# A change to a kernel

A Trainium2 kernel in raw Bass. Each change is traced through the code before it is run; then its result is given, and at the end why.

## The inputs

From the reference program:

~~~python
D_MODEL = 1024
BATCH = 1
SEQ = 512
DEPTH = 2
HEAD_DIM = 64
N_GROUP_HEADS = 4
GROUP_WIDTH = N_GROUP_HEADS * HEAD_DIM
N_MIXERS = 4
MIX_WIDTH = N_MIXERS * GROUP_WIDTH
ROPE_THETA = 500000.0
ROPE_FRACTION = 4
RMS_EPS = 1e-6
MOBA_BLOCK = 256
MOBA_TOPK = 3
MOBA_Q_CHUNK = 16
RWKV_DECAY_LORA = 64
RWKV_A_LORA = 64
RWKV_GATE_LORA = 128
RWKV_LN_EPS = 64e-5
RWKV_SPLITS = [GROUP_WIDTH, RWKV_DECAY_LORA, GROUP_WIDTH, GROUP_WIDTH, RWKV_A_LORA, RWKV_GATE_LORA]
RWKV_WIDTH = sum(RWKV_SPLITS)
SGU_CHUNK = 128
DIFF_QK_DIM = HEAD_DIM // 2
DIFF_Q_BLOCK = 128
DIFF_SUBLN_EPS = 1e-5
A_COLS = 3 * GROUP_WIDTH
B_COLS = RWKV_WIDTH
C_COLS = 2 * GROUP_WIDTH
D_COLS = 3 * GROUP_WIDTH
IN_WIDTH = A_COLS + B_COLS + C_COLS + D_COLS
N_EXPERT_GROUPS = 4
EXPERTS_PER_GROUP = 8
N_EXPERTS = N_EXPERT_GROUPS * EXPERTS_PER_GROUP
EXPERT_TOPK = 2
EXPERT_FF = D_MODEL // 2
MOE_ROW_BLOCK = 128
kernel_name = 'hybrid_moba_rwkv7_sgu_diffattn_hmoe'
~~~

The reference program's inputs, by name, type and shape:

~~~text
x: float32 [1, 512, 1024]
norm1_g: float32 [2, 1024]
w_in: float32 [2, 1024, 3072]
rwkv_mu: float32 [2, 1024]
rwkv_w0: float32 [2, 256]
rwkv_w2: float32 [2, 64, 256]
rwkv_a0: float32 [2, 256]
rwkv_a2: float32 [2, 64, 256]
rwkv_g2: float32 [2, 128, 256]
rwkv_kk: float32 [2, 256]
rwkv_ka: float32 [2, 256]
rwkv_rk: float32 [2, 4, 64]
rwkv_ln_g: float32 [2, 256]
rwkv_ln_b: float32 [2, 256]
sgu_ln_g: float32 [2, 256]
sgu_ln_b: float32 [2, 256]
sgu_w: float32 [2, 4, 128, 128]
sgu_b: float32 [2, 4, 128]
diff_lq1: float32 [2, 32]
diff_lk1: float32 [2, 32]
diff_lq2: float32 [2, 32]
diff_lk2: float32 [2, 32]
diff_subln_g: float32 [2, 64]
w_out: float32 [2, 1024, 1024]
norm2_g: float32 [2, 1024]
router_group_w: float32 [2, 1024, 4]
router_group_b: float32 [2, 4]
router_expert_w: float32 [2, 1024, 32]
router_expert_b: float32 [2, 32]
moe_w_gate: float32 [2, 32, 1024, 512]
moe_w_up: float32 [2, 32, 1024, 512]
moe_w_down: float32 [2, 32, 512, 1024]
final_g: float32 [1024]
~~~

## The kernel

This version passes the check below. Parts that the changes do not touch are left out, as marked.

~~~python
import math
from contextlib import ExitStack
import concourse.bass as bass
from concourse import mybir
import numpy as np
F32 = mybir.dt.float32
I32 = mybir.dt.int32
U8 = mybir.dt.uint8
ALU = mybir.AluOpType
ACT = mybir.ActivationFunctionType
AX = mybir.AxisListType
P = 128
SEQ, D, DEPTH = 512, 1024, 2
NT = SEQ // P
KD = D // P
HEADS, HD, GW = 4, 64, 256
NE, GROUPS, EPG, FF = 32, 4, 8, 512
KF = FF // P
CAP = 64
NOV = (2 * SEQ - NE) // CAP
# ... lines 21 to 27 stand in the diff
RMS_EPS, SUBLN_EPS, LN_EPS, RWKV_LN_EPS = 1e-6, 1e-5, 1e-5, 64e-5
LOG_DECAY = -math.exp(-0.5)
UNITS_PER_STEP = [1] * 7 + [1] * 4 + [2, 1, 1, 4] + [1] * 3 + [1] * 12 + [2, 0]
LATE_STEPS = [4, 1, 1, 1, 1, 1, 1, 1, 2, 2, 2]
LB = 16
# ... lines 33 to 40 left out
CF, NCF = layout([("ident", P), ("causal", P), ("unit", 4 * P), ("head", P), ("ones", P),
# ... lines 42 to 45 left out
PR, NPR = layout([("sgug", GW), ("sgub", GW), ("subln", HD), ("lq1", 32), ("lk1", 32), ("lq2", 32),
                  ("lk2", 32), ("lam", 1), ("oml", 1), ("rb", NR)])
def build(nc, x, w_in, w_out, pcol, prow, w2a2, g2, sguT, router, norm2_g, w_gate, w_up, w_down,
          final_g, cf, cm, out):
    ctx, of_layer = ExitStack(), ExitStack()
    with ctx:
        def sb(name, n, dt=F32):
            return ctx.enter_context(nc.sbuf_tensor(name, [P, n], dt))
        def view(t, lo, n, pat=None, **kw):
            v = t[:, lo:lo + n]
            return v.rearrange(pat, **kw) if pat else v
        sems = []
        def sem(name):
            sems.append(of_layer.enter_context(nc.semaphore(name)))
            return sems[-1]
        X = sb("X", NT * D)
        XNTb = sb("XNT", KD * SEQ)
        RING = sb("RING", 6 * 4096)
        TOK = sb("TOK", 4 * 2048)
        XSb = sb("XS", 8 * SEQ)
        SC = sb("SCAN", 4096)
# ... lines 67 to 69 left out
        PRs = sb("PROW", NPR)
        OMU = sb("OMU", 8)
        OKA = sb("OKA", 2)
        RT = sb("ROUTER", KD * NR)
        SM = sb("SMALL", 300)
        WT = sb("WT", 8)
        TABLE = sb("TABLE", 2 * NBLK)
        OVI = sb("OVI", NOV + 1, I32)
        IOTA = sb("IOTA", CAP)
        SOLVE = sb("SOLVE", 3 * LB * LB)
        PSALL = ctx.enter_context(nc.psum_tensor("banks", [P, 8 * BN], F32))
        PS = [PSALL[:, i * BN:(i + 1) * BN] for i in range(8)]
        def cst(name):
            lo, n = CF[name]
# ... lines 84 to 86 left out
        def pr(name):
            lo, n = PR[name]
            return PRs[:, lo:lo + n]
        X3 = X[:, :].rearrange("p (i d) -> p i d", i=NT)
        XNT = XNTb[:, :].rearrange("p (k t) -> p k t", k=KD)
# ... lines 92 to 94 left out
        SLOT = [RING[:, s * 4096:(s + 1) * 4096] for s in range(6)]
# ... lines 96 to 116 left out
        XS = XSb[:, :].rearrange("p (g t) -> p g t", g=8)
        AR = view(SC, 0, 2048, "p (c m w t) -> p c m w t", c=2, m=4, w=2)
        BT = view(SC, 2048, 1024, "p (c t) -> p c t", c=2)
        KT = view(SC, 3072, 1024, "p (c t) -> p c t", c=2)
        FINAL = view(TOK, 4096, D)
        ZERO = view(TOK, 4096, D)
# ... lines 123 to 128 stand in the diff
        HS = view(XSb, 2048, 256)
        HID = view(XSb, 2304, 256)
        HIDJ = view(XSb, 2304, 256, "p (q j) -> p j q", j=2)
        HT = view(XSb, 2560, 256, "p (j s) -> p j s", j=2)
# ... lines 133 to 148 stand in the diff
        def small(n):
            lo = small_at[0]
            small_at[0] += n
            assert small_at[0] <= 300
            return SM[:, lo:lo + n]
        ss1, rs1, ss2, rs2 = small(4), small(4), small(4), small(4)
        epend, enbeg, carry = small(8), small(8), small(8)
        nmx, sums, rsum = small(48), small(48), small(48)
        lamt, lamv = small(4), small(1)
        bnv, bns, srs = small(8), small(24), small(4)
        dss = small(16)
# ... lines 160 to 173 stand in the diff
        wu_v = w_up.rearrange("l e (p k) f -> (l e) p (k f)", p=P)
        wd_v = w_down.rearrange("l e (f p j) d -> (l e) p f (j d)", p=P, j=2)
        row_in = ctx.enter_context(nc.semaphore("row_in"))
        const_in = ctx.enter_context(nc.semaphore("const_in"))
        row_named = ctx.enter_context(nc.semaphore("row_named"))
        x_in = ctx.enter_context(nc.semaphore("x_in"))
# ... lines 180 to 187 stand in the diff
            def _(sp):
                xv = x.rearrange("b (i p) d -> p (b i) d", p=P)
                sp.dma_start(X3[:, 0:2, :], xv[:, 0:2, :]).then_inc(x_in, 16)
                sp.dma_start(X3[:, 2:4, :], xv[:, 2:4, :]).then_inc(row_in, 16)
                sp.dma_start(CFs[:, :], cf).then_inc(const_in, 16)
                sp.dma_start(SLOT[5][:, 0:14 * P], cm).then_inc(const_in, 16)
# ... lines 194 to 225 left out
        slot_full = [sem(f"slot_full{s}") for s in range(6)]
# ... lines 227 to 232 left out
        vec, gp, root_in, root_out = sem("vec"), sem("gp"), sem("root_in"), sem("root_out")
# ... lines 234 to 237 left out
        for m in "AD":
            mix[m] = {n: sem(f"{n}{m}") for n in (
# ... lines 240 to 243 left out
        mixed_done, mt_ps, mt_a, mt_v = sem("mixed_done"), sem("mt_ps"), sem("mt_a"), sem("mt_v")
        res_ps, res_added = sem("res_ps"), sem("res_added")
        n2_squares, n2_turned, n2_copied_a, n2_copied_v = (
            sem("n2_squares"), sem("n2_turned"), sem("n2_copied_a"), sem("n2_copied_v"))
        logits, exp_in, exp_done, chosen, ranks, routed = sem("logits"), sem("exp_in"), sem("exp_done"), sem("chosen"), sem("ranks"), sem("routed")
        xt_ps, xt_copied = sem("xt_ps"), sem("xt_copied")
        gate_ps, up_ps, gated, hidden = sem("gate_ps"), sem("up_ps"), sem("gated"), sem("hidden")
# ... lines 251 to 262 stand in the diff
                + [("t", (b, i)) for b in range(1, 4) for i in range(NT)])
        LATE = PROJ.index(("t", (1, 1)))
        bank_of = [g % 8 if g < LATE else (0, 5)[g % 2] for g in range(len(PROJ))]
        def mixer_steps():
            steps = ([("P", q) for q in range(4)] + ["T"] + [("V", n) for n in range(3)] + [("L", n) for n in range(1, 4)] + [(part, ch) for ch in range(4) for part in "ZBS"]
# ... lines 268 to 290 left out
        full0 = (3, 3, 2, 0, 0, 0)
        def ring(e, m):
            q = 3 * e + m
            return (q + 2) % 6 if q < 6 else (q + 4) % 6
        MT_OF = {0: 0, 1: 1, 4: 2, 5: 3, 6: 4, 7: 5}
        unit_of = [(i, h) for i in range(NT) for h in range(HEADS)]
        with nc.Fori(0, DEPTH) as layer:
            with nc.Block() as block:
                @block.sync
                def _(sp):
                    one = bass.ds(layer, 1)
                    sp.dma_start(PCs[:, :], pcol[one].rearrange("a p n -> p (a n)")).then_inc(pcol_in, 16)
                    for n in range(6):
                        if n >= 3:
                            sp.wait_ge(proj_ps, BLOCK_USED[n - 3])
# ... lines 306 to 316 stand in the diff
                                         (W2A2, w2a2[one].rearrange("a p n -> p (a n)")),
                                         (G2, g2[one].rearrange("a p n -> p (a n)")),
                                         (SGT, sguT[one].rearrange("a p h t -> p (a h) t")),
                                         (RT[:, :], router[one].rearrange("a p n -> p (a n)")),
                                         (G2K, norm2_g[one, :].rearrange("a (p k) -> (a p) k", k=KD))):
                            sp.dma_start(dst, src).then_inc(params_in, 16)
                        sp.wait_ge(table_blank, 2)
                        sp.dma_start(table_s, TABLE[0:CAP, :]).then_inc(table_reset, 16)
                    def move_blocks(m):
# ... lines 326 to 328 left out
                        for b in range(NB):
                            sp.dma_start(inv_u[:, b].rearrange("u r c -> r u c"), UB[at[b], :, at[b]]).then_inc(s["blocks"], 16)
# ... lines 331 to 343 left out
                    def load(e, m, dst, full):
                        src = (wg_v, wu_v, wd_v)[m][bass.ds(layer * NE + e, 1)]
                        if m < 2:
                            sp.dma_start(dst, src.rearrange("a p n -> p (a n)")).then_inc(full, 16)
                        else:
                            sp.dma_start(dst.rearrange("p (f n) -> p f n", f=2),
                                         src.rearrange("a p f n -> p (a f) n")).then_inc(full, 16)
# ... lines 351 to 371 left out
                    sp.wait_ge(gate_ps, 1)
                    fill(3, 1)
                    sp.wait_ge(up_ps, 1)
                    fill(3, 2)
                    sp.wait_ge(y2_ps, 1)
                    fill(4, 0)
                    sp.wait_ge(gate_ps, 2)
                    fill(4, 1)
                    sp.wait_ge(up_ps, 2)
                    fill(4, 2)
                    sp.wait_ge(y2_ps, 2)
                    fill(5, 0)
                    sp.wait_ge(up_ps, 4)
# ... lines 385 to 391 stand in the diff
                            load(e, 0, SLOT[ring(4 + h, 0)], slot_full[ring(4 + h, 0)])
                            sp.wait_ge(up_ps, e - 1)
# ... lines 394 to 415 stand in the diff
                def _(pe):
                    mm, tr = nc.tensor.matmul, nc.tensor.transpose
                    ident = cst("ident")
# ... lines 419 to 424 left out
                    def project(g):
                        kind, a = PROJ[g]
                        bank = PS[bank_of[g]]
# ... lines 428 to 582 left out
                    def attn(m, u):
# ... lines 584 to 595 left out
                        if u < 16:
                            i, h = unit_of[u]
                            w = (i + 1) * P
                            for a in range(nm):
# ... lines 600 to 602 left out
                                if m == "A":
                                    rows = slice((h % 2) * 64, (h % 2) * 64 + 64)
                                else:
                                    rows = slice((h % 2) * 64 + a * 32, (h % 2) * 64 + a * 32 + 32)
# ... lines 607 to 681 left out
                    before_me = CFs[:, CF["unit"][0]:CF["unit"][0] + P]
                    for b in range(NT):
# ... lines 684 to 712 stand in the diff
                        for j in range(2):
                            last = tr(PS[4][:, j * P:(j + 1) * P], HIDJ[:, j, :], ident)
                        last.then_inc(done, 1)
                    def down(w):
                        w = w.rearrange("p (k d) -> p k d", k=KF)
                        for k in range(KF):
                            f, j = divmod(k, 2)
                            for n in range(2):
                                last = mm(PS[5][n * CAP:(n + 1) * CAP, :], HT[:, j, f * CAP:(f + 1) * CAP], w[:, k, n * BN:(n + 1) * BN],
                                          start=(k == 0), stop=(k == KF - 1))
                        return last
                    def first_weights(e, m):
                        slot = ring(e, m)
                        pe.wait_ge(slot_full[slot], 16 * (full0[slot] + 1 + (e == 3)))
                        return SLOT[slot]
                    def weights(i, h, m):
                        slot = ring(4 + h, m)
                        pe.wait_ge(slot_full[slot], 16 * (i + full0[slot] + (h == 1 and m >= 1)))
                        return SLOT[slot]
                    def extra(x):
                        pe.wait_ge(extra_full[x], 16)
# ... lines 734 to 801 stand in the diff
                    ac = nc.scalar.activation
                    roots = [0]
                    def root(t):
                        roots[0] += 1
                        act.wait_ge(root_in, roots[0])
                        ac(t, t, ACT.Sqrt).then_inc(root_out, 1)
                    act.wait_ge(pcol_in, 16)
                    act.wait_ge(n1_scaled, 4)
                    for k in range(0, KD, 2):
                        act.wait_ge(n1_turned, k + 1)
                        ac(XNT[:, k, :], PS[k][:, :], ACT.Copy, scale=pc("g1", k)).then_inc(n1_copied_a, 1)
# ... lines 813 to 887 left out
                    def attn(m, u):
                        s, nm = mix[m], 2 if m == "D" else 1
                        if u == 0:
                            scale = float(HD) ** -0.5 if m == "A" else 32.0 ** -0.5
# ... lines 892 to 917 left out
                    def copy_x(i):
                        act.wait_ge(n2_squares, i + 1)
                        act.wait_ge(n2_turned, i + 1)
                        ac(X2T[:, i, 0:4, :].rearrange("p k t -> p (k t)"), PS[2 * (i % 2)][:, :], ACT.Copy).then_inc(n2_copied_a, 1)
                    for i in range(NT):
# ... lines 923 to 925 left out
                        ac(X2T[:, i, :, :].rearrange("p k t -> p (k t)"), X3[:, i, :], ACT.Square, accum_out=ss2[:, i:i + 1]).then_inc(n2_squares, 1)
                        if i == NT - 1:
                            copy_x(i)
                        root(rs2[:, i:i + 1])
                    act.wait_ge(exp_in, 1)
# ... lines 931 to 950 stand in the diff
                    root(rs1)
                @block.vector
                def _(dve):
                    V = nc.vector
                    count, roots = [0], [0]
                    def link(ins):
                        count[0] += 1
                        ins.then_inc(vec, 1)
                        dve.wait_ge(vec, count[0])
                    def root(out, ss, scale, eps):
                        V.tensor_scalar(out, ss, scale, eps, ALU.mult, ALU.add).then_inc(root_in, 1)
# ... lines 962 to 1189 left out
                    rv = lambda lo, n: RW[:, lo:lo + n]
# ... lines 1191 to 1222 left out
                    W2 = WT[:, :].rearrange("p (i j) -> p i j", j=2)
# ... lines 1224 to 1256 left out
                    for j, o in enumerate((rv(396, 128), rv(164, 128))):
                        link(V.tensor_tensor(o, o, rv(0, 128), ALU.mult))
                        link(V.tensor_reduce(SPOT[:, 4 * j:4 * j + 4], o.rearrange("p (i e) -> p i e", i=NT), AX.X, ALU.add))
                    near = 1.5 * 2.0 ** 29
# ... lines 1261 to 1282 stand in the diff
                        else:
# ... lines 1284 to 1295 stand in the diff
                        dve.wait_ge(gated, e + 1)
                        dve.wait_ge(up_ps, e + 1)
# ... lines 1298 to 1345 stand in the diff
                        ins = V.scalar_tensor_tensor(X3[:, i, :], YG[n], WTK[:, n:n + 1], X3[:, i, :], ALU.mult, ALU.add)
                        ins.then_inc(combined, 1)
# ... lines 1348 to 1351 left out
                def _(pool):
                    G = nc.gpsimd
                    done = [0]
                    def link(ins):
                        done[0] += 1
                        ins.then_inc(gp, 1)
                        pool.wait_ge(gp, done[0])
# ... lines 1359 to 1381 left out
                    for buf in (DB, EB):
                        G.tensor_copy(buf, eye).then_inc(mix["D"]["eye"], 1)
                    pool.wait_ge(row_named, 4)
                    pool.wait_ge(slots_zeroed, 16 * ZEROING)
                    pool.wait_ge(table_reset, 16)
                    pool.wait_ge(routed, 1)
# ... lines 1388 to 1394 stand in the diff
                    for half in range(2):
                        pool.dma_start(TABLE[half * CAP:(half + 1) * CAP, :], table_s).then_inc(table_in, 16)
                    pool.wait_ge(table_in, 32 * (layer + 1))
                    pool.sem_inc(pe_passed, 1)
# ... lines 1399 to 1404 left out
                    def gather_rows(i):
                        pool.indirect_dma_start(XR, None, xd[:, :], bass.IndirectOffsetOnAxis(ap=XROW[:, i:i + 1], axis=0),
                                                bounds_check=SEQ - 1, oob_is_err=False).then_inc(rows_full, 16)
# ... lines 1408 to 1411 left out
                    for e in range(NE):
                        i, h = divmod(e, 2)
                        if h == 1 and i + 2 < NE // 2:
                            pool.wait_ge(xt_ps, i + 1)
                            gather_rows(i + 2)
# ... lines 1417 to 1427 stand in the diff
                    for n in range(8):
                        i, j = divmod(n, 2)
                        pool.dma_start(YG[n], yd[j * SEQ + i * P:j * SEQ + (i + 1) * P, :]).then_inc(gathered[i // 2], 16)
            lo, hi = min(s.num for s in sems), max(s.num for s in sems)
            nc.all_engine_barrier(sems_to_clear=range(lo, hi + 1))
        of_layer.close()
        fin_done, fin_out = (ctx.enter_context(nc.semaphore(n)) for n in ("fin_done", "fin_out"))
# ... lines 1435 to 1447 left out
def constants():
    t = np.arange(P)
    cf = np.zeros((P, NCF), np.float32)
    def put(name, a):
        lo, n = CF[name]
        cf[:, lo:lo + n] = a
    before, upto = t[:, None] < t[None, :], t[:, None] <= t[None, :]
# ... lines 1455 to 1476 left out
def kernel(x, norm1_g, w_in, rwkv_mu, rwkv_w0, rwkv_w2, rwkv_a0, rwkv_a2, rwkv_g2, rwkv_kk, rwkv_ka, rwkv_rk,
# ... lines 1478 to 1484 left out
    wd0, k0 = b0 + 256, b0 + 320
# ... lines 1486 to 1490 left out
    blocks = [sum(tiles[:4], []), sum(tiles[4:], []), rng(0, 512), rng(512, 256) + rng(d0 + 512, 256),
              rng(c0, 512), rng(d0, 512)]
    def slots(w, cols):
# ... lines 1494 to 1522 left out
~~~

## The check

Each version is built for the chip and then run in the instruction-level simulator with its race detector on. The run must end, and the outputs must be finite and agree with the reference within bounds. A version can fail by a data race, a semaphore race, a deadlock, NaN or inf, wrong values, a read of memory that it has not written, or a refusal by the build. The simulator fills memory that was never written with NaN and refuses most reads of bytes that still belong to an earlier tile.

## Change 1, to the kernel above

~~~diff
--- before.py
+++ after.py
@@ -21,7 +21,8 @@
 NBLK = 48
 NOWHERE = 4096.0
 ZB_N = 4
-ZEROING = -(-NOV // ZB_N) + 2 * SEQ // CAP // ZB_N
+ZEROING = 2 * SEQ // CAP // ZB_N
+OV_PAIR = 9
 NR = GROUPS + NE
 BN = 512
 NEG = -1.0e30
@@ -123,6 +124,7 @@
         SOLVE_U, SOLVE_E, SOLVE_D = (view(SOLVE, i * LB * LB, LB * LB, "p (r c) -> p r c", r=LB)[0:8 * NB] for i in range(3))
         SOLVE_T = view(SOLVE, 2 * LB * LB, LB * LB)[0:8 * NB]
         EXTRA = [SC[:, :], XNTb[:, :], TOK[:, 0:4096], TOK[:, 4096:8192]]
+        OVER = [TOK[:, 0:4096], TOK[:, 4096:8192], SC[:, :]]
         X2T = view(XSb, 0, 4096, "p (i k t) -> p i k t", i=NT, k=KD)
         XR = view(XSb, 0, 1024)
         XT = view(XSb, 1024, KD * P, "p (k s) -> p k s", k=KD)
@@ -133,16 +135,21 @@
         YS = [view(XSb, 2816 + b * 512, 512) for b in range(2)]
         YG = [view(XNTb, n * 1024, 1024) for n in range(4)] + [view(SC, n * 1024, 1024) for n in range(4)]
         RW = view(XSb, 0, 768)
-        FIRST = [view(XSb, lo, BN) for lo in (3328, 2048)]
+        FIRST = view(XSb, 3328, BN)
         HOT = view(XSb, 2816, NT * P, "p (i s) -> p i s", i=NT)
-        AT, OVAT = (view(SOLVE, lo, 8).bitcast(I32) for lo in (704, 712))
+        AT = view(SOLVE, 704, 8).bitcast(I32)
         XROW = view(SOLVE, 720, NE // 2).bitcast(I32)
         YROW = view(SOLVE, 736, NE).bitcast(I32)
         PICKS = view(SOLVE, 0, (NT + 2) * NE)
         SHARE_T = view(SOLVE, 192, 512)
-        SHARE_A = view(XSb, 3840, 256, "p (i s) -> p i s", i=NT)
-        SHARE_B = view(XSb, 2304, 256, "p (i s) -> p i s", i=NT)
-        SHARE = view(XSb, 2816, 512, "p (i h s) -> p i h s", i=NT, h=2)
+        EQ_A = view(XSb, 3840, 256, "p (i s) -> p i s", i=NT)
+        EQ_B = view(RT, 0, 256, "p (i s) -> p i s", i=NT)
+        OV_PICK = view(XSb, 2048, 256, "p (i s) -> p i s", i=NT)
+        SHARE = view(XSb, 2304, 512, "p (i h s) -> p i h s", i=NT, h=2)
+        XT_OV = view(XSb, 2304, 512, "p (k s) -> p k s", k=KD)
+        XR_OV = view(PRs, 0, BN)
+        Y_OV = view(PRs, 0, BN)
+        OV_SUM = view(XNTb, 0, 4096, "p (i d) -> p i d", i=NT)
         FAR = view(XSb, 3840, NE)
         BLK = TABLE[:, :].rearrange("p (e w) -> p e w", w=2)
         small_at = [0]
@@ -160,14 +167,12 @@
         lane, upper = small(1), small(1)
         TAG = small(16).rearrange("p (n w) -> p n w", w=2)
         G2K, SPOT, WTK = small(KD), small(8), small(8)
-        hot2, rs_ov = small(8), small(1)
+        hot2 = small(8)
         inv_u, inv_d, inv_e = (nc.dram_tensor(f"inv_{n}", (8, NB, LB, LB), F32).ap() for n in "ude")
         xd = nc.dram_tensor("x_rows", (SEQ, D), F32).ap()
-        xov = nc.dram_tensor("x_over", (NOV * CAP, D), F32).ap()
         yd = nc.dram_tensor("y_rows", (2 * SEQ, D), F32).ap()
         table = nc.dram_tensor("slot_table", (CAP * NBLK, 2), F32).ap()
         table_s = table.rearrange("(s e) w -> s (e w)", e=NBLK)
-        xov_e = xov.rearrange("(e s) d -> e s d", s=CAP)
         yd_e = yd.rearrange("(e s) d -> e s d", s=CAP)
         y_halves = yd.rearrange("r (n d) -> (r n) d", n=2)
         wg_v = w_gate.rearrange("l e (p k) f -> (l e) p (k f)", p=P)
@@ -180,8 +185,8 @@
         first_norm = ctx.enter_context(nc.semaphore("first_norm"))
         slots_zeroed = ctx.enter_context(nc.semaphore("slots_zeroed"))
         y2_stored = [ctx.enter_context(nc.semaphore(f"y2_stored{h}")) for h in range(2)]
-        scattered, table_in, rows_full, over_sent = (
-            ctx.enter_context(nc.semaphore(n)) for n in ("scattered", "table_in", "rows_full", "over_sent"))
+        scattered, table_in, rows_full = (
+            ctx.enter_context(nc.semaphore(n)) for n in ("scattered", "table_in", "rows_full"))
         gathered = [ctx.enter_context(nc.semaphore(f"gathered{i}")) for i in range(2)]
         with nc.Block() as block:
             @block.sync
@@ -251,12 +256,11 @@
         ht_ps, ht_copied = sem("ht_ps"), sem("ht_copied")
         pe_passed = sem("pe_passed")
         y2_ps, y2_copied = sem("y2_ps"), sem("y2_copied")
-        ov_out, ov_share, ov_copied, ov_sum, ov_added = (
-            sem("ov_out"), sem("ov_share"), sem("ov_copied"), sem("ov_sum"), sem("ov_added"))
+        ov_in, ov_used, ov_made, ov_ps, ov_gated, ov_copied, ov_added = (
+            sem("ov_in"), sem("ov_used"), sem("ov_made"), sem("ov_ps"), sem("ov_gated"), sem("ov_copied"), sem("ov_added"))
         extra_full = [sem(f"extra_full{m}") for m in range(4)]
         combined = sem("combined")
         first_hot, picked, pick_copied = sem("first_hot"), sem("picked"), sem("pick_copied")
-        over_in = sem("over_in")
         lam_rt, sgu_done = sem("lam_rt"), sem("sgu_done")
         PROJ = ([("b", g) for g in range(8)] + [("t", (0, 0))] + [("l", n) for n in range(6)]
                 + [("n", c) for c in range(2)] + [("t", (0, i)) for i in range(1, NT)]
@@ -306,11 +310,9 @@
                         sp.dma_start(SLOT[n % 3], w_in[one, n].rearrange("a p n -> p (a n)")).then_inc(slot_full[n % 3], 16)
                         if n == 2:
                             with sp.If(layer < 1):
-                                for rows, blocks in ((xov_e, NOV), (yd_e, 2 * SEQ // CAP)):
-                                    for e in range(0, blocks, ZB_N):
-                                        k = min(ZB_N, blocks - e)
-                                        sp.dma_start(rows[e:e + k, :, :].rearrange("e s d -> s e d"),
-                                                     ZERO[0:CAP, None, :].to_broadcast([CAP, k, D])).then_inc(slots_zeroed, 16)
+                                for e in range(0, 2 * SEQ // CAP, ZB_N):
+                                    sp.dma_start(yd_e[e:e + ZB_N, :, :].rearrange("e s d -> s e d"),
+                                                 ZERO[0:CAP, None, :].to_broadcast([CAP, ZB_N, D])).then_inc(slots_zeroed, 16)
                         if n > 0:
                             continue
                         for dst, src in ((PRs[:, :], prow[one, :].to_broadcast([P, NPR])),
@@ -385,7 +387,7 @@
                     fill(5, 1)
                     sp.wait_ge(y2_ps, 4)
                     fill(5, 2)
-                    with sp.Fori(3, NE // 2) as i:
+                    def fill_pair(i):
                         for h in range(2):
                             e = 2 * i + h
                             sp.wait_ge(gate_ps, e - 1)
@@ -394,22 +396,18 @@
                             load(e, 1, SLOT[ring(4 + h, 1)], slot_full[ring(4 + h, 1)])
                             sp.wait_ge(y2_ps, e - 1)
                             load(e, 2, SLOT[ring(4 + h, 2)], slot_full[ring(4 + h, 2)])
-                    sp.wait_ge(routed, 3)
+                    with sp.Fori(3, OV_PAIR) as i:
+                        fill_pair(i)
+                    sp.wait_ge(routed, 2)
                     nov = sp.value_load(OVI[0:1, NOV:NOV + 1], min_val=0, max_val=NOV)
                     with sp.If(nov > 0):
                         with sp.Fori(0, nov) as j:
                             e = sp.value_load(OVI[0:1, bass.ds(j, 1)], min_val=0, max_val=NE - 1)
-                            sp.wait_ge(xt_ps, NE // 2 - 1)
-                            sp.wait_ge(over_sent, 128 * (layer + 1))
-                            sp.dma_start(XR[0:CAP, :], xov_e[bass.ds(j, 1)].rearrange("a s d -> s (a d)")).then_inc(over_in, 16)
-                            sp.wait_ge(gate_ps, NE - 1)
-                            load(e, 0, SLOT[ring(4, 0)], slot_full[ring(4, 0)])
-                            sp.wait_ge(up_ps, NE - 1)
-                            load(e, 1, SLOT[ring(4, 1)], slot_full[ring(4, 1)])
-                            sp.wait_ge(y2_ps, NE - 1)
-                            load(e, 2, SLOT[ring(4, 2)], slot_full[ring(4, 2)])
-                            sp.wait_ge(ov_out, j + 1)
-                            sp.sem_inc(pe_passed, 1)
+                            sp.wait_ge(ov_used, j + 1)
+                            for m in range(3):
+                                load(e, m, OVER[m], ov_in)
+                    with sp.Fori(OV_PAIR, NE // 2) as i:
+                        fill_pair(i)
                     sp.wait_ge(gate_ps, NE)
                     sp.dma_start(FINAL, final_g.rearrange("(a n) -> a n", a=1).to_broadcast([P, D])).then_inc(row_in, 16)
                 @block.tensor
@@ -684,29 +682,30 @@
                         lo = b + 1 if b else 0
                         mm(PS[2][:, lo * NE:(NT + 1) * NE], cst("ones"), PICKS[:, (lo - b) * NE:(NT + 1 - b) * NE], start=(b == 0), stop=False)
                     mm(PS[2][:, 0:(NT + 1) * NE], before_me, PICKS[:, NE:], start=False, stop=True).then_inc(ranks, 1)
-                    def pick_rows():
-                        for half in range(2):
-                            for i in range(NT):
-                                last = mm(PS[6 + half][:, :], HOT[:, i, :], X3[:, i, half * BN:(half + 1) * BN],
+                    def pick_rows(e):
+                        for i in range(NT):
+                            for n in range(2):
+                                last = mm(PS[6][n * CAP:(n + 1) * CAP, :], HOT[:, i, e * CAP:(e + 1) * CAP], X3[:, i, n * BN:(n + 1) * BN],
                                           start=(i == 0), stop=(i == NT - 1))
-                            last.then_inc(picked, 1)
-                        pe.wait_ge(pick_copied, 2)
-                        for half in range(2):
-                            part = FIRST[half].rearrange("s (p k) -> s p k", k=KD)
-                            for k in range(KD):
-                                last = mm(PS[k // 4][half * CAP:(half + 1) * CAP, (k % 4) * P:(k % 4 + 1) * P], part[:, :, k], ident,
-                                          start=True, stop=True)
+                        last.then_inc(picked, 1)
+                    def turn_picked(e):
+                        pe.wait_ge(pick_copied, e + 1)
+                        halves = FIRST.rearrange("r (p k) -> r p k", k=KD)
+                        for k in range(KD):
+                            for n in range(2):
+                                part = slice(n * CAP, (n + 1) * CAP)
+                                last = mm(PS[e][part, k * CAP:(k + 1) * CAP], halves[part, :, k], ident[part, part], start=True, stop=True)
                         last.then_inc(picked, 1)
                     def turn_rows(n, done):
                         rows = XR[0:n, :].rearrange("s (p k) -> s p k", k=KD)
                         for k in range(KD):
                             last = tr(PS[k // 4][:, (k % 4) * P:(k % 4) * P + n], rows[:, :, k], ident[0:n, 0:n])
                         last.then_inc(done, 1)
-                    def gate_or_up(w, bank, h):
+                    def gate_or_up(w, bank, rows):
                         w = w.rearrange("p (k n) -> p k n", k=KD)
                         for k in range(KD):
                             for f in range(2):
-                                last = mm(bank[f * CAP:(f + 1) * CAP, 0:256], XT[:, k, h * CAP:(h + 1) * CAP], w[:, k, f * 256:(f + 1) * 256],
+                                last = mm(bank[f * CAP:(f + 1) * CAP, 0:256], rows[:, k, :], w[:, k, f * 256:(f + 1) * 256],
                                           start=(k == 0), stop=(k == KD - 1))
                         return last
                     def turn_hidden(done):
@@ -734,68 +733,89 @@
                         return EXTRA[x]
                     def expert(i, h, of, last=False):
                         e = 2 * i + h
-                        if h == 0:
-                            pe.wait_ge(xt_copied, i + 1)
-                        gate_or_up(of(0), PS[2], h).then_inc(gate_ps, 1)
-                        gate_or_up(of(1), PS[3], h).then_inc(up_ps, 1)
+                        early = e if isinstance(e, int) else NE
+                        if h == 0 or early == 1:
+                            pe.wait_ge(xt_copied, i + 2 if early else 1)
+                        gate_or_up(of(0), PS[2], XT[:, :, h * CAP:(h + 1) * CAP]).then_inc(gate_ps, 1)
+                        gate_or_up(of(1), PS[3], XT[:, :, h * CAP:(h + 1) * CAP]).then_inc(up_ps, 1)
                         if h == 1 and not last:
                             pe.wait_ge(rows_full, 8 * (NE - 2) * layer + 16 * (i + 1))
                             pe.sem_inc(pe_passed, 1)
                             turn_rows(P, xt_ps)
+                        if early == 0:
+                            pick_rows(1)
                         pe.wait_ge(hidden, e + 1)
                         turn_hidden(ht_ps)
+                        if early == 0:
+                            turn_picked(1)
                         pe.wait_ge(y2_copied, e + 1)
                         pe.wait_ge(ht_copied, e + 1)
                         down(of(2)).then_inc(y2_ps, 1)
                     pe.wait_ge(first_hot, 1)
-                    pick_rows()
+                    pick_rows(0)
+                    turn_picked(0)
                     for h in range(2):
                         expert(0, h, lambda m: first_weights(h, m))
                     expert(1, 0, extra)
                     expert(1, 1, lambda m: first_weights(3, m) if m else extra(3))
-                    with pe.Fori(2, NE // 2 - 1) as i:
+                    def overflow(j):
+                        pe.wait_ge(ov_made, 7 * j + 7)
+                        pe.sem_inc(pe_passed, 1)
+                        for i in range(NT):
+                            for n in range(2):
+                                last = mm(PS[6][n * CAP:(n + 1) * CAP, :], OV_PICK[:, i, :], X3[:, i, n * BN:(n + 1) * BN],
+                                          start=(i == 0), stop=(i == NT - 1))
+                        last.then_inc(ov_ps, 1)
+                        for i in range(NT):
+                            last = tr(PS[7][:, i * P:(i + 1) * P], SHARE[:, i].rearrange("p h s -> p (h s)"), ident)
+                        last.then_inc(ov_ps, 1)
+                        pe.wait_ge(ov_copied, 6 * j + 1)
+                        pe.sem_inc(pe_passed, 1)
+                        halves = XR_OV.rearrange("r (p k) -> r p k", k=KD)
+                        for k in range(KD):
+                            for n in range(2):
+                                part = slice(n * CAP, (n + 1) * CAP)
+                                last = mm(PS[0][part, k * CAP:(k + 1) * CAP], halves[part, :, k], ident[part, part], start=True, stop=True)
+                        last.then_inc(ov_ps, 1)
+                        pe.wait_ge(ov_in, 48 * (j + 1))
+                        pe.sem_inc(pe_passed, 1)
+                        pe.wait_ge(ov_copied, 6 * j + 3)
+                        pe.sem_inc(pe_passed, 1)
+                        gate_or_up(OVER[0], PS[2], XT_OV).then_inc(ov_ps, 1)
+                        gate_or_up(OVER[1], PS[3], XT_OV).then_inc(ov_ps, 1)
+                        pe.wait_ge(ov_copied, 6 * j + 4)
+                        pe.sem_inc(pe_passed, 1)
+                        turn_hidden(ov_ps)
+                        pe.wait_ge(ov_copied, 6 * j + 5)
+                        pe.sem_inc(pe_passed, 1)
+                        down(OVER[2]).then_inc(ov_ps, 1)
+                        pe.wait_ge(ov_copied, 6 * j + 6)
+                        pe.sem_inc(ov_used, 1)
+                        for r in range(8):
+                            i, n = divmod(r, 2)
+                            if r >= 4:
+                                pe.wait_ge(ov_added, 8 * j + r - 2)
+                                pe.sem_inc(pe_passed, 1)
+                            part = slice(n * CAP, (n + 1) * CAP)
+                            mm(PS[(7, 0, 1, 6)[r % 4]][:, :], SHARE_T[part, i * P:(i + 1) * P], Y_OV[part, :],
+                               start=True, stop=True).then_inc(ov_ps, 1)
+                        pe.wait_ge(ov_added, 8 * j + 9)
+                        pe.sem_inc(pe_passed, 1)
+                    pe.wait_ge(ht_copied, 4)
+                    pe.sem_inc(ov_used, 1)
+                    with pe.Fori(2, OV_PAIR) as i:
+                        expert(i, 0, lambda m: weights(i, 0, m))
+                        expert(i, 1, lambda m: weights(i, 1, m))
+                    nov = pe.value_load(OVI[0:1, NOV:NOV + 1], min_val=0, max_val=NOV)
+                    with pe.If(nov > 0):
+                        with pe.Fori(0, nov) as j:
+                            overflow(j)
+                    pe.nop()
+                    with pe.Fori(OV_PAIR, NE // 2 - 1) as i:
                         expert(i, 0, lambda m: weights(i, 0, m))
                         expert(i, 1, lambda m: weights(i, 1, m))
                     expert(NE // 2 - 1, 0, lambda m: weights(NE // 2 - 1, 0, m))
                     expert(NE // 2 - 1, 1, lambda m: weights(NE // 2 - 1, 1, m), last=True)
-                    nov = pe.value_load(OVI[0:1, NOV:NOV + 1], min_val=0, max_val=NOV)
-                    with pe.If(nov > 0):
-                        with pe.Fori(0, nov) as j:
-                            pe.wait_ge(over_in, 16 * (j + 1))
-                            pe.sem_inc(pe_passed, 1)
-                            turn_rows(CAP, xt_ps)
-                            pe.wait_ge(xt_copied, NE // 2 + 1 + j)
-                            def again(m):
-                                slot = ring(4, m)
-                                pe.wait_ge(slot_full[slot], 16 * (j + full0[slot] + 16))
-                                return SLOT[slot]
-                            gate_or_up(again(0), PS[2], 0).then_inc(gate_ps, 1)
-                            gate_or_up(again(1), PS[3], 0).then_inc(up_ps, 1)
-                            pe.wait_ge(hidden, NE + 1 + j)
-                            pe.sem_inc(pe_passed, 1)
-                            turn_hidden(ht_ps)
-                            pe.wait_ge(y2_copied, NE + 1)
-                            pe.wait_ge(ht_copied, NE + 1 + j)
-                            down(again(2)).then_inc(y2_ps, 1)
-                            pe.wait_ge(ov_share, 8 * j + 8)
-                            pe.sem_inc(pe_passed, 1)
-                            for i in range(NT):
-                                last = tr(PS[6][:, i * P:(i + 1) * P], SHARE[:, i].rearrange("p h s -> p (h s)"), ident)
-                            last.then_inc(ov_sum, 1)
-                            pe.wait_ge(ov_copied, j + 1)
-                            pe.sem_inc(pe_passed, 1)
-                            pe.wait_ge(ov_out, j + 1)
-                            pe.sem_inc(pe_passed, 1)
-                            for r in range(8):
-                                i, n = divmod(r, 2)
-                                if r >= 4:
-                                    pe.wait_ge(ov_added, 8 * j + r - 3)
-                                    pe.sem_inc(pe_passed, 1)
-                                rows = slice(n * CAP, (n + 1) * CAP)
-                                mm(PS[(7, 0, 1, 6)[r % 4]][:, :], SHARE_T[rows, i * P:(i + 1) * P], YS[0][rows, :],
-                                   start=True, stop=True).then_inc(ov_sum, 1)
-                            pe.wait_ge(ov_added, 8 * j + 8)
-                            pe.sem_inc(pe_passed, 1)
                     pe.nop()
                 @block.scalar
                 def _(act):
@@ -931,20 +951,25 @@
                     ac(RW[:, 640:640 + 16], RW[:, 640:640 + 16], ACT.Exp).then_inc(exp_done, 1)
                     act.wait_ge(exp_in, 2)
                     ac(RW[:, 656:660], RW[:, 656:660], ACT.Exp).then_inc(exp_done, 1)
-                    act.wait_ge(picked, 1)
-                    ac(FIRST[0], PS[6][:, :], ACT.Copy).then_inc(pick_copied, 1)
-                    for e in range(NE):
-                        if e == 2:
-                            act.wait_ge(table_in, 32 * (layer + 1))
-                        act.wait_ge(gate_ps, e + 1)
-                        ac(HS, PS[2][:, 0:256], ACT.Silu, scale=BLK[:, e, 1:2] if e >= 2 else 1.0).then_inc(gated, 1)
+                    def copy_picked(e):
+                        act.wait_ge(picked, 2 * e + 1)
+                        ac(FIRST, PS[6][:, :], ACT.Copy).then_inc(pick_copied, 1)
+                    copy_picked(0)
+                    def gates(first, last):
+                        for e in range(first, last):
+                            if e == 2:
+                                act.wait_ge(table_in, 32 * (layer + 1))
+                            act.wait_ge(gate_ps, e + 1)
+                            ac(HS, PS[2][:, 0:256], ACT.Silu, scale=BLK[:, e, 1:2] if e >= 2 else 1.0).then_inc(gated, 1)
+                            if e == 0:
+                                copy_picked(1)
+                    gates(0, 2 * OV_PAIR)
                     nov = act.value_load(OVI[0:1, NOV:NOV + 1], min_val=0, max_val=NOV)
                     with act.If(nov > 0):
                         with act.Fori(0, nov) as j:
-                            act.wait_ge(ov_share, 8 * j + 1)
-                            act.sem_inc(pe_passed, 1)
-                            act.wait_ge(gate_ps, NE + 1 + j)
-                            ac(HS, PS[2][:, 0:256], ACT.Silu, scale=rs_ov).then_inc(gated, 1)
+                            act.wait_ge(ov_ps, 15 * j + 4)
+                            ac(HS, PS[2][:, 0:256], ACT.Silu).then_inc(ov_gated, 1)
+                    gates(2 * OV_PAIR, NE)
                     for i in range(NT):
                         act.wait_ge(combined, 2 * i + 2)
                         ac(XNTb[:, i * D:(i + 1) * D], X3[:, i, :], ACT.Square, accum_out=ss1[:, i:i + 1]).then_inc(n1_squares, 1)
@@ -1261,22 +1286,24 @@
                     link(V.tensor_scalar(rv(144, 8), SPOT, -31.5, near, ALU.add, ALU.add))
                     link(V.tensor_scalar(rv(144, 8), rv(144, 8), -near, (CAP * NBLK - 1.0) / CAP, ALU.add, ALU.mult))
                     V.scalar_tensor_tensor(AT[:, :], SPOT, float(NBLK), rv(144, 8), ALU.mult, ALU.subtract).then_inc(routed, 1)
-                    link(V.tensor_scalar(rv(152, 8), SPOT, NE * CAP - 0.5, 2.0 * NOWHERE, ALU.is_lt, ALU.mult))
-                    V.scalar_tensor_tensor(OVAT[:, :], SPOT, -float(NE * CAP), rv(152, 8), ALU.add, ALU.add).then_inc(routed, 1)
+                    def copy_rows():
+                        return V.tensor_tensor(XT, PSALL[:, 0:2 * BN].rearrange("p (k s) -> p k s", k=KD), G2K[:, :, None].to_broadcast([P, KD, P]),
+                                               ALU.mult)
+                    def copy_picked(e):
+                        dve.wait_ge(picked, 2 * e + 2)
+                        V.tensor_tensor(XT[:, :, e * CAP:(e + 1) * CAP], PS[e][:, :].rearrange("p (k s) -> p k s", k=KD),
+                                        G2K[:, :, None].to_broadcast([P, KD, CAP]), ALU.mult).then_inc(xt_copied, 1)
+                    copy_picked(0)
                     spot_ij = SPOT.rearrange("p (j i) -> p i j", j=2)
                     link(V.scalar_tensor_tensor(WTK.rearrange("p (i j) -> p i j", j=2), spot_ij, NE * CAP - 0.5, W2, ALU.is_lt, ALU.mult))
                     link(V.tensor_scalar(SPOT, SPOT, -float(NE * CAP), None, ALU.add))
-                    cmp = XSb[:, 1024:1024 + NOV * NE].rearrange("p (b e) -> p b e", b=NOV)
+                    cmp = XSb[:, 2304:2304 + NOV * NE].rearrange("p (b e) -> p b e", b=NOV)
                     link(V.tensor_tensor(cmp, ends[:, None, :].to_broadcast([P, NOV, NE]),
                                          cst("blocks")[:, :, None].to_broadcast([P, NOV, NE]), ALU.is_le))
                     link(V.tensor_reduce(rv(620, NOV), cmp, AX.X, ALU.add))
                     link(V.tensor_copy(OVI[:, 0:NOV], rv(620, NOV)))
                     link(V.tensor_copy(OVI[:, NOV:NOV + 1], ends[:, NE - 1:NE]))
                     dve.sem_inc(routed, 1)
-                    def copy_rows(k0, k1, n):
-                        k = k1 - k0
-                        return V.tensor_tensor(XT[:, k0:k1, 0:n], PSALL[:, k0 * P:k1 * P].rearrange("p (k s) -> p k s", k=k)[:, :, 0:n],
-                                               G2K[:, k0:k1, None].to_broadcast([P, k, n]), ALU.mult)
                     def hide(done, rs=None):
                         if rs is None:
                             V.tensor_tensor(HID, HS, PS[3][:, 0:256], ALU.mult).then_inc(done, 1)
@@ -1284,12 +1311,8 @@
                             V.scalar_tensor_tensor(HID, PS[3][:, 0:256], rs, HS, ALU.mult, ALU.mult).then_inc(done, 1)
                     def copy_hidden(done):
                         V.tensor_copy(HT.rearrange("p j s -> p (j s)"), PS[4][:, 0:256]).then_inc(done, 1)
-                    dve.wait_ge(picked, 2)
-                    V.tensor_copy(FIRST[1], PS[7][:, :]).then_inc(pick_copied, 1)
-                    dve.wait_ge(picked, 3)
-                    copy_rows(0, 8, P).then_inc(xt_copied, 1)
                     dve.sem_inc(y2_copied, 1)
-                    for e in range(NE):
+                    def finish_expert(e):
                         i, h = divmod(e, 2)
                         if e == 2:
                             dve.wait_ge(table_in, 32 * (layer + 1))
@@ -1298,48 +1321,63 @@
                         hide(hidden, BLK[:, e, 1:2] if e >= 2 else None)
                         dve.wait_ge(ht_ps, e + 1)
                         copy_hidden(ht_copied)
+                        if e == 0:
+                            copy_picked(1)
                         if h == 1 and e < NE - 1:
                             dve.wait_ge(xt_ps, i + 1)
-                            copy_rows(0, 8, P).then_inc(xt_copied, 1)
+                            copy_rows().then_inc(xt_copied, 1)
                         dve.wait_ge(y2_ps, e + 1)
                         if i:
                             dve.wait_ge(y2_stored[h], 8 * NE * layer + 16 * i)
                         V.tensor_copy(YS[h], PS[5][:, :]).then_inc(y2_copied, 1)
+                    for e in range(2 * OV_PAIR):
+                        finish_expert(e)
                     nov = dve.value_load(OVI[0:1, NOV:NOV + 1], min_val=0, max_val=NOV)
                     with dve.If(nov > 0):
+                        V.memset(OV_SUM, 0.0).then_inc(ov_added, 1)
                         with dve.Fori(0, nov) as j:
-                            dve.wait_ge(y2_stored[0], 8 * NE * (layer + 1))
-                            dve.sem_inc(pe_passed, 1)
                             shape = [P, NT, CAP]
-                            V.tensor_copy(rs_ov, BLK[:, bass.ds(NE + j, 1), 1]).then_inc(ov_share, 1)
-                            V.tensor_tensor(SHARE_A, IOTA[:, None, :].to_broadcast(shape), SPOT[:, 0:4, None].to_broadcast(shape), ALU.is_equal).then_inc(ov_share, 1)
-                            dve.wait_ge(ov_share, 8 * j + 2)
-                            V.tensor_tensor(SHARE_A, SHARE_A, W2[:, :, 0:1].to_broadcast(shape), ALU.mult).then_inc(ov_share, 1)
-                            dve.wait_ge(ov_share, 8 * j + 3)
-                            V.tensor_tensor(SHARE_B, IOTA[:, None, :].to_broadcast(shape), SPOT[:, 4:8, None].to_broadcast(shape), ALU.is_equal).then_inc(ov_share, 1)
-                            dve.wait_ge(ov_share, 8 * j + 4)
-                            V.tensor_tensor(SHARE_B, SHARE_B, W2[:, :, 1:2].to_broadcast(shape), ALU.mult).then_inc(ov_share, 1)
-                            dve.wait_ge(ov_share, 8 * j + 5)
-                            V.tensor_tensor(SHARE_A, SHARE_A, SHARE_B, ALU.add).then_inc(ov_share, 1)
-                            dve.wait_ge(ov_share, 8 * j + 6)
-                            V.tensor_copy(SHARE, SHARE_A[:, :, None, :].to_broadcast([P, NT, 2, CAP])).then_inc(ov_share, 1)
-                            V.tensor_scalar(SPOT, SPOT, -float(CAP), None, ALU.add).then_inc(ov_share, 1)
-                            dve.wait_ge(xt_ps, NE // 2 + j)
-                            copy_rows(0, 8, CAP).then_inc(xt_copied, 1)
-                            dve.wait_ge(gated, NE + 1 + j)
-                            dve.wait_ge(up_ps, NE + 1 + j)
-                            hide(hidden, rs_ov)
-                            dve.wait_ge(ht_ps, NE + 1 + j)
-                            copy_hidden(ht_copied)
-                            dve.wait_ge(ov_sum, 9 * j + 1)
-                            V.tensor_copy(SHARE_T, PS[6][:, :]).then_inc(ov_copied, 1)
-                            dve.wait_ge(y2_ps, NE + 1 + j)
-                            V.tensor_copy(YS[0], PS[5][:, :]).then_inc(ov_out, 1)
+                            slots, spot = IOTA[:, None, :].to_broadcast(shape), lambda n: SPOT[:, n:n + NT, None].to_broadcast(shape)
+                            V.tensor_tensor(EQ_A, slots, spot(0), ALU.is_equal).then_inc(ov_made, 1)
+                            V.tensor_tensor(EQ_B, slots, spot(NT), ALU.is_equal).then_inc(ov_made, 1)
+                            dve.wait_ge(ov_made, 7 * j + 2)
+                            V.tensor_tensor(OV_PICK, EQ_A, EQ_B, ALU.add).then_inc(ov_made, 1)
+                            dve.wait_ge(ov_made, 7 * j + 3)
+                            V.tensor_tensor(OV_PICK, OV_PICK, rs2[:, :, None].to_broadcast(shape), ALU.mult).then_inc(ov_made, 1)
+                            V.tensor_tensor(EQ_A, EQ_A, W2[:, :, 0:1].to_broadcast(shape), ALU.mult).then_inc(ov_made, 1)
+                            V.tensor_tensor(EQ_B, EQ_B, W2[:, :, 1:2].to_broadcast(shape), ALU.mult).then_inc(ov_made, 1)
+                            dve.wait_ge(ov_made, 7 * j + 6)
+                            twice = [P, NT, 2, CAP]
+                            V.tensor_tensor(SHARE, EQ_A[:, :, None, :].to_broadcast(twice), EQ_B[:, :, None, :].to_broadcast(twice), ALU.add).then_inc(ov_made, 1)
+                            V.tensor_scalar(SPOT, SPOT, -float(CAP), None, ALU.add)
+                            dve.wait_ge(ov_ps, 15 * j + 1)
+                            V.tensor_copy(XR_OV, PS[6][:, :]).then_inc(ov_copied, 1)
+                            dve.wait_ge(ov_ps, 15 * j + 2)
+                            V.tensor_copy(SHARE_T, PS[7][:, :]).then_inc(ov_copied, 1)
+                            dve.wait_ge(ov_ps, 15 * j + 3)
+                            V.tensor_tensor(XT_OV, PS[0][:, :].rearrange("p (k s) -> p k s", k=KD), G2K[:, :, None].to_broadcast([P, KD, CAP]),
+                                            ALU.mult).then_inc(ov_copied, 1)
+                            dve.wait_ge(ov_gated, j + 1)
+                            dve.wait_ge(ov_ps, 15 * j + 5)
+                            hide(ov_copied)
+                            dve.wait_ge(ov_ps, 15 * j + 6)
+                            copy_hidden(ov_copied)
+                            dve.wait_ge(ov_ps, 15 * j + 7)
+                            V.tensor_copy(Y_OV, PS[5][:, :]).then_inc(ov_copied, 1)
                             for r in range(8):
                                 i, n = divmod(r, 2)
-                                dve.wait_ge(ov_sum, 9 * j + r + 2)
-                                xv = X3[:, i, n * BN:(n + 1) * BN]
-                                V.tensor_tensor(xv, PS[(7, 0, 1, 6)[r % 4]][:, :], xv, ALU.add).then_inc(ov_added, 1)
+                                dve.wait_ge(ov_ps, 15 * j + r + 8)
+                                if r == 0:
+                                    dve.wait_ge(ov_added, 8 * j + 1)
+                                sv = OV_SUM[:, i, n * BN:(n + 1) * BN]
+                                V.tensor_tensor(sv, PS[(7, 0, 1, 6)[r % 4]][:, :], sv, ALU.add).then_inc(ov_added, 1)
+                            dve.wait_ge(ov_added, 8 * j + 9)
+                        for i in range(NT):
+                            V.tensor_tensor(X3[:, i, :], X3[:, i, :], OV_SUM[:, i, :], ALU.add).then_inc(ov_added, 1)
+                        dve.wait_ge(ov_added, 8 * nov + 5)
+                        dve.sem_inc(pe_passed, 1)
+                    for e in range(2 * OV_PAIR, NE):
+                        finish_expert(e)
                     for n in range(8):
                         i, j = divmod(n, 2)
                         dve.wait_ge(gathered[i // 2], 64 * (layer + 1))
@@ -1388,7 +1426,7 @@
                     for n in range(8):
                         pool.indirect_dma_start(table[:, :], bass.IndirectOffsetOnAxis(ap=AT[:, n:n + 1], axis=0),
                                                 TAG[:, n, :], None).then_inc(scattered, 16)
-                    pool.wait_ge(routed, 3)
+                    pool.wait_ge(routed, 2)
                     link(G.memset(XR, 0.0))
                     pool.wait_ge(scattered, 128 * (layer + 1))
                     pool.sem_inc(pe_passed, 1)
@@ -1417,11 +1455,6 @@
                         pool.wait_ge(y2_copied, e + 2)
                         pool.indirect_dma_start(y_halves, bass.IndirectOffsetOnAxis(ap=YROW[:, e:e + 1], axis=0),
                                                 YS[h], None, bounds_check=4 * SEQ - 1, oob_is_err=False).then_inc(y2_stored[h], 16)
-                        if 1 <= e <= 4:
-                            for n in range(2 * e - 2, 2 * e):
-                                pool.indirect_dma_start(xov[:, :], bass.IndirectOffsetOnAxis(ap=OVAT[:, n:n + 1], axis=0),
-                                                        X3[:, n % NT, :], None, bounds_check=NOV * CAP - 1, oob_is_err=False).then_inc(over_sent, 16)
-                    pool.wait_ge(over_sent, 128 * (layer + 1))
                     for h in range(2):
                         pool.wait_ge(y2_stored[h], 8 * NE * (layer + 1))
                     pool.sem_inc(pe_passed, 1)
~~~

### Trace

**Step 1. Hunks in order.**
- Constants: `ZEROING` loses its `NOV` part; `OV_PAIR = 9`.
- Views: `OVER` (TOK halves, SC); `FIRST` becomes one buffer; `EQ_A`, `EQ_B` (RT), `OV_PICK`, `SHARE` at XSb 2304, `XT_OV`, `XR_OV`/`Y_OV` (PRs), `OV_SUM` (XNTb).
- `rs_ov`, `xov`, `OVAT`, `over_sent`, `over_in`, `ov_out`, `ov_share`, `ov_sum` are removed; seven `ov_*` semaphores replace them.
- SP: four zeroing DMAs; overflow weight loads move between pairs 8 and 9.
- PE: picks and turns one expert at a time (banks 6, 0, 1); `overflow(j)` sits before pair 9.
- ACT and DVE: loops split at expert 18, with overflow between.
- Pool: `routed` target 2, scatters into `xov` removed.

**Step 2. Zeroing and `routed`.** `range(0, 16, 4)` gives 4 DMAs and `ZEROING` = 1024/64/4 = 4, so the pool's `16 * ZEROING` = 64 is met. `routed` gets one increment at `AT` and one at `dve.sem_inc(routed, 1)`. SP and pool wait for 2.

**Step 3. First pick.** `pick_rows(0)` fills bank 6: half n on partitions 64n to 64n+63, columns 0-511. Does `start` for n=1 erase n=0? The Trainium skill's PSUM page makes the zero region bank × written quadrants, and the halves use quadrants 0-1 and 2-3. No loss. `FIRST` row (n, s) holds features 512n + 8p + k; the turn puts them on partition 64n + p, plane k, matching the `"s (p k)"` layout of `turn_rows`.

**Step 4. Diagonal tiles.** `PS[e][part, ...]` from `halves[part, :, k]` alternates row tile 0 with row tile 64 in one bank. Do they collide? The PSUM page measures the collision for different row tiles in one bank × quadrant, and also quotes a general AWS warning about row tiles in one bank. Here outputs are in disjoint quadrants, which by the measured rule is clean; a small doubt stays.

**Step 5. `picked`, `pick_copied`, `xt_copied`.** `picked`: pick(0)=1, turn(0)=2, pick(1)=3, turn(1)=4. ACT waits 1 and 3, DVE 2 and 4. ACT overwrites `FIRST` after 3, which follows turn(0) because matmuls complete in order. Bank 6 is rewritten after `pick_copied` 1. `xt_copied`: e=0 waits 1, e=1 waits 2, e=2 waits 3 (after `copy_rows`), pair 9 waits 11 = 2 picked copies + 9 row copies. Expert 1's `turn_rows` writes banks 0 and 1 after wait 2 has covered both reads.
Could expert 0 lock? PE issues gate, up, pick(1), then waits `hidden` 1. ACT gives `gated` before its copy. DVE hides, copies hidden, then waits `picked` 4. PE needs `pick_copied` 2 from ACT only. No cycle.

**Step 6. XSb around the pick.** `YS[0]` (2816-3328) covers `HOT`; it is written after `y2_ps` 1, and pick(1) was issued before that `down`. `YS[1]` covers `FIRST` (3328-3840) and is written after `y2_ps` 2, behind turn(1). `cmp` takes 15·32 = 480 from 2304, ending at 2784, below `HOT` and clear of `XT`, which now already holds data. `HID` and `HT` come later on DVE.

**Step 7. SP and overflow weights.** PE increments `ov_used` after `ht_copied` 4. Are the EXTRA readers of TOK and SC finished? Expert 2's `down` is covered by DVE's wait for `y2_ps` 3, before its `ht_copied` 4; expert 3's gate by `hidden` 4. SP for j=0 waits 1 and issues three loads, 48 counts. PE waits `48 * (j + 1)`, then increments `ov_used` after `ov_copied` 6j+6, so loads of j+1 never mix into the wait of j. SP has filled pairs 3 to 8 already, so PE reaches the overflow; fills for pair 9 need `gate_ps` 18 at most, already given.

**Step 8. Counts.** `ov_made`: 7 per trip, PE waits 7j+7. `ov_ps`: pick 1, share 2, turn 3, gate 4, up 5, hidden 6, down 7, r gives 8 to 15; DVE waits 1, 2, 3, 5, 6, 7 and r+8; ACT waits 4. `ov_copied`: 6 per trip, PE waits 1, 3, 4, 5, 6. `ov_added`: memset 1, then 8 per trip. r=4 reuses bank 7 after r=0's add, count 8j+2, and the code waits `8 * j + r - 2` = 8j+2. r=7 waits 8j+5, the add of r=3. End 8j+9; after the four X3 adds 8·nov+5. For j=1, turn waits 7, gate waits 9, end 17, as incremented.

**Step 9. Buffers in overflow.** `OV_PICK` is `HS` (2048-2304): PE reads it before `ov_ps` 1, ACT writes `HS` after 4. `SHARE` is `XT_OV` (2304-2816): PE finishes reading at 2, DVE writes `XT_OV` after 3. `HID` overwrites its lower part after 5, when gate and up have both read it; `HT` follows after 6. At j=0 `HT` of expert 17 was released by `y2_ps` 18. Pair 9's `XT` (1024-2048) and pair 10's gathered `XR`, and both `YS` with stores in flight, are untouched. `EQ_A` ends at 4096; `EQ_B` needs 256 of RT's 288. `XR_OV` takes 512 of `PROW`, exactly `sgug` and `sgub`, dead after the mixer; `Y_OV` follows the turn's read. `SHARE_T` is SOLVE 192-704, below `AT`.

**Step 10. Banks.** Turned rows for pair 9 lie in banks 0 and 1 until DVE's `copy_rows` in expert 17; overflow touches bank 0 after `ov_made` 7, later on DVE's FIFO. Bank 7's first r write follows the `SHARE_T` copy, bank 6's follows the `XR_OV` copy.

**Step 11. DVE hazards.** Both `EQ` writes are waited (7j+2), the `OV_PICK` add (7j+3), the products (7j+6). The `SPOT` subtraction carries no increment. Does trip j+1 read it stale? Later DVE operations complete, are observed by PE and waited for, down to `ov_added` 8j+9; on a FIFO engine the subtraction is finished. The X3 adds read `OV_SUM` after the trailing 8j+9, and the last wait covers them before combining.

**Step 12. Values.** `OV_PICK` is scaled by `rs2`, so Silu with scale 1 and `hide` without `rs` give the normalised product. X3 is not altered during the loop since sums go to `OV_SUM`; later blocks pick original rows. `WTK` is zero for overflow picks, whose `yd` rows are zeroed or finite leftovers. The line that finalises `rs2` is left out.

**Step 13. Afterwards.** `YG` in XNTb and SC is gathered after all `y2_stored`, hence after experts 18-31 on DVE, behind the `OV_SUM` reads and the `OVER[2]` reads. `FINAL` follows `gate_ps` 32, behind `OVER[1]`. Expert 18 finds `y2_copied` 19 = 1 + 18.

**Step 14. Weighing.** No fault follows from printed lines. The riskiest new access is `OV_PICK`/`XT_OV` over the live `HS`/`HID`/`HT` bytes, closed by `act.wait_ge(ov_ps, 15 * j + 4)` and `dve.wait_ge(ov_ps, 15 * j + 5)`. Remaining doubt lies in the diagonal tiles and the increment-free `SPOT` write. The forecast is a pass.

Verdict before the run: it passes the check (chance of passing: 80 in 100).

### Result

The version passed the check. It also gave the right result on a Trainium2 chip.

## Why change 1 passed

A near version failed with a data race:

~~~text
RaceCondition: Single-core race (core 0)
WRITE(XS) without proper synchronization with prior op READ(XS) which is DVE instruction #499, but this WRITE is only synchronized with DVE instructions through #495.
Prior Instruction I-4206 : DVE TensorReduce wait:S[vec]>=281 out=[dt.float32@XS_set+620:[[4096, 128], [1, 15]]] in=[dt.float32@XS_set+2048:[[4096, 128], [32, 15], [1, 32]]] op=AluOpType.add axis=AxisListType.X  update:S[vec]++1
Current Instruction I-3085 : ACT Activation wait:S[gate_ps]>=1 out=[dt.float32@XS_set+2048:[[4096, 128], [1, 256]]] in=[dt.float32@banks_set+1024:[[4096, 128], [1, 256]], 0, 1, 0] func=ActivationFunctionType.Silu  update:S[gated]++1
~~~

From that version to this one:

~~~diff
--- before.py
+++ after.py
@@ -1298,5 +1298,5 @@
                     link(V.scalar_tensor_tensor(WTK.rearrange("p (i j) -> p i j", j=2), spot_ij, NE * CAP - 0.5, W2, ALU.is_lt, ALU.mult))
                     link(V.tensor_scalar(SPOT, SPOT, -float(NE * CAP), None, ALU.add))
-                    cmp = XSb[:, 2048:2048 + NOV * NE].rearrange("p (b e) -> p b e", b=NOV)
+                    cmp = XSb[:, 2304:2304 + NOV * NE].rearrange("p (b e) -> p b e", b=NOV)
                     link(V.tensor_tensor(cmp, ends[:, None, :].to_broadcast([P, NOV, NE]),
                                          cst("blocks")[:, :, None].to_broadcast([P, NOV, NE]), ALU.is_le))
~~~

The place closest to breaking is the scratch `cmp`. In the kernel before the change it sat at XSb 1024, inside `XT`. DVE wrote `XT` only later in its own queue, through `copy_rows(0, 8, P)`, after `dve.wait_ge(picked, 3)`.

The change puts `copy_picked(0)` ahead of `cmp`. `XT` is then live, so `cmp` has to move, and PE can run expert 0's gate while DVE still builds `cmp`.

The near version put `cmp` at 2048 to 2528, across `HS` (2048 to 2304). For expert 0, ACT's Silu on `HS` waits only `act.wait_ge(gate_ps, e + 1)`. The message shows this: I-3085 waits `S[gate_ps]>=1` and is ordered with DVE only through #495, likely the `copy_picked(0)` write. The reduction I-4206, which reads from 2048, is #499.

`XSb[:, 2304:2304 + NOV * NE]` covers 2304 to 2784. Those bytes belong to `HID` and `HT`, whose next printed writers, `hide` and `copy_hidden`, are DVE instructions behind the linked reduction. The range ends below `HOT` (2816), which PE still reads for `pick_rows(1)`, and lies above `XT` (1024 to 2048) and `HS`. The deciding rule, that a write on one engine needs a semaphore path from another engine's earlier read, comes from the message; the addresses come from the code.

The trace in hindsight. Step 6 decided the near version's spot: `cmp` is "below `HOT` and clear of `XT`", with "`HID` and `HT` come later on DVE". Recounted, 15·32 = 480 and the end is 2784. It never names `HS` or ACT's early Silu, the pair that raced, so that risk is closed only by its numbers. Steps 7 to 11 recount correctly: three loads giving 48 counts of `ov_in` per trip, 7 `ov_made`, 15 `ov_ps`, 6 `ov_copied`, 8 `ov_added` plus the memset. Steps 9 and 12 rest partly on left-out lines: the last use of `sgug` and `sgub`, and the final `rs2`. The simulator and chip results settle Step 4's doubt about diagonal tiles for the picks that ran. Whether these inputs entered the overflow loop is not shown.

To carry over. When a change issues an engine's hand-off earlier, list the scratch that engine still uses after it, and check each range against the buffers that other engines may now write, here `cmp` against `HS`.
